# A change to a kernel

A Trainium2 kernel in raw Bass. Each change is traced through the code before it is run; then its result is given, and at the end why.

## The inputs

From the reference program:

~~~python
D_MODEL = 1024
BATCH = 1
SEQ = 2048
DEPTH = 1
M_HEADS = 4
M_DH = D_MODEL // 8
M_W = M_HEADS * M_DH
M_CHUNK = 64
CONV_K = 4
F_HEADS = 8
F_DH = D_MODEL // 16
F_W = F_HEADS * F_DH
Q_BLOCK = 128
D_MIX = M_W + F_W
EPS = 1e-6
SPLITS = (M_W, M_W, M_W, M_W, M_W, M_HEADS, M_HEADS,
          F_W, F_W, F_W, F_W, F_HEADS)
SPLIT_IDX = [int(s) for s in np.cumsum(SPLITS)[:-1]]
D_IN = int(sum(SPLITS))
kernel_name = "hymba_mlstm_fox_adaln_layer"
_drawn_inputs = setup_inputs
def setup_inputs(seed: int = 0) -> dict:
    key = jax.random.key(seed)
    ks = jax.random.split(key, 16)
    f32 = jnp.float32
    x = jax.random.normal(ks[0], (BATCH, SEQ, D_MODEL), f32)
    c = jax.random.normal(ks[1], (BATCH, D_MODEL), f32)
    norm_g = 1.0 + 0.02 * jax.random.normal(ks[2], (DEPTH, D_MODEL), f32)
    w_ada = 0.5 * D_MODEL ** -0.5 * jax.random.normal(ks[3], (DEPTH, D_MODEL, 3 * D_MODEL), f32)
    b_ada = 0.02 * jax.random.normal(ks[4], (DEPTH, 3 * D_MODEL), f32)
    w_in = D_MODEL ** -0.5 * jax.random.normal(ks[5], (DEPTH, D_MODEL, D_IN), f32)
    conv_w = CONV_K ** -0.5 * jax.random.normal(ks[6], (DEPTH, CONV_K, 2 * M_W), f32)
    conv_b = 0.01 * jax.random.normal(ks[7], (DEPTH, 2 * M_W), f32)
    b_igate = 0.1 * jax.random.normal(ks[8], (DEPTH, M_HEADS), f32)
    b_fgate_m = (jnp.linspace(3.0, 6.0, M_HEADS, dtype=f32)[None, :]
                 + 0.1 * jax.random.normal(ks[9], (DEPTH, M_HEADS), f32))
    mlstm_norm_g = 1.0 + 0.02 * jax.random.normal(ks[10], (DEPTH, M_W), f32)
    b_fgate_f = (jnp.linspace(1.0, 5.0, F_HEADS, dtype=f32)[None, :]
                 + 0.1 * jax.random.normal(ks[11], (DEPTH, F_HEADS), f32))
    fox_qnorm_g = 1.0 + 0.02 * jax.random.normal(ks[12], (DEPTH, F_DH), f32)
    fox_knorm_g = 1.0 + 0.02 * jax.random.normal(ks[13], (DEPTH, F_DH), f32)
    w_out = D_MIX ** -0.5 * jax.random.normal(ks[14], (DEPTH, D_MIX, D_MODEL), f32)
    return {"x": x, "c": c, "norm_g": norm_g, "w_ada": w_ada, "b_ada": b_ada,
            "w_in": w_in, "conv_w": conv_w, "conv_b": conv_b, "b_igate": b_igate,
            "b_fgate_m": b_fgate_m, "mlstm_norm_g": mlstm_norm_g, "b_fgate_f": b_fgate_f,
            "fox_qnorm_g": fox_qnorm_g, "fox_knorm_g": fox_knorm_g, "w_out": w_out}
def setup_inputs(seed=0):
    import zlib
    import numpy as np
    out = dict(_drawn_inputs(seed))
    spreads = {}
    factors = {'norm_g': 6.396,
     'b_ada': 2.937,
     'conv_b': 64.0,
     'b_igate': 64.0,
     'mlstm_norm_g': 29.023,
     'fox_qnorm_g': 8.0,
     'fox_knorm_g': 8.0}
    for name, (base, spread) in spreads.items():
        noise = np.random.default_rng([zlib.crc32(name.encode()), seed]).standard_normal(out[name].shape)
        drawn = base * np.exp(spread * noise) if base else spread * noise
        out[name] = __import__('jax').numpy.asarray(drawn.astype(out[name].dtype))
    for name, factor in factors.items():
        out[name] = (out[name] * factor).astype(out[name].dtype)
    return out
~~~

## The kernel

This version passes the check below. Parts that the changes do not touch are left out, as marked.

~~~python
import math
from contextlib import ExitStack
import concourse.bass as bass
from concourse import mybir
F32 = mybir.dt.float32
F32R = mybir.dt.float32r
ALU = mybir.AluOpType
ACT = mybir.ActivationFunctionType
AX_X = mybir.AxisListType.X
P = 128
D_MODEL = 1024
SEQ = 2048
EPS = 1e-6
KT = D_MODEL // P
TT = SEQ // P
NB = 512
TB = SEQ // NB
M_HEADS, M_DH = 4, 128
# ... lines 19 to 30 left out
PARAM_ROWS = ADA_ROWS + 3 * KT
CHUNK = 128
CHUNKS = SEQ // CHUNK
A_FV, A_MV, A_MO, A_MQ, A_MK, A_MZ, A_FZ = (i * M_HEADS for i in range(7))
# ... lines 35 to 41 left out
def modulate_and_project(nc, block, a, scratch, keep, fox):
    with ExitStack() as ctx:
        def sb(name, shape, dt=F32):
            return ctx.enter_context(nc.sbuf_tensor("a_" + name, shape, dt))
        def sem(name):
            return ctx.enter_context(nc.semaphore("a_" + name))
        params, qk_gain = keep["params"], keep["qk_gain"]
        w_land, w_hi, w_lo = keep["w_in_land"], keep["w_in_hi"], keep["w_in_lo"]
        h_hi = sb("h_hi", [P, KT, SEQ], F32R)
        with nc.sbuf_tensor("a_ada_rows", [P, KT, SEQ], F32) as ada_land:
            pass
        h_lo = sb("h_lo", [P, KT, SEQ], F32R)
# ... lines 54 to 60 left out
        with ExitStack() as late:
            def lsb(name, shape, dt=F32):
                return late.enter_context(nc.sbuf_tensor("a1_" + name, shape, dt))
            w_gates = lsb("w_gates", [P, KT, GATE_ROWS], F32R)
            u_copy, work, stage = keep["u_copy"], keep["work"], keep["stage"]
            ps_u = late.enter_context(nc.psum_tensor("a1_ps_u", [P, 2, TB, NB], F32))
# ... lines 67 to 69 left out
            ring = [u_copy[:, 0], u_copy[:, 1], work[:, :], stage[:, 1]]
            ON_ACT = 2
# ... lines 72 to 85 left out
            unused = [squares[:, :, :], h_hi[:, KT - 2:, SEQ - NB:]]
# ... lines 87 to 89 left out
            ps_first = ps_h + [ps_u[:, 0, b, :] for b in range(1, TB)]
# ... lines 91 to 157 left out
            stored = sem("stored")
# ... lines 159 to 169 left out
            G = M_HEADS
# ... lines 171 to 173 left out
            END = 9 * G
            assert END == U_TILES and G % 2 == 0
            PARTS = [slice(0, (TB - 1) * NB), slice((TB - 1) * NB, SEQ)]
            fox["after"] = {"u_psum": u_psum, "half_free": half_free, "stored": stored, "w_split": w_split,
# ... lines 178 to 180 left out
            def _(sp):
# ... lines 182 to 202 left out
                        for q in range(2, len(PIECES)):
                            load_piece(q)
                    if i == 3:
                        load_w(1, F_Q + P)
                def load_ada(k):
                    sp.dma_start(stage[:, 1, k % 2 * D_MODEL:(k % 2 + 1) * D_MODEL],
                                 a["w_ada"][0, k * P:(k + 1) * P, 2 * D_MODEL:]).then_inc(ada_landed[k % 2], 16)
                for first, count, column in LOADS:
                    if first == TURN + G:
                        sp.wait_ge(stored, (TURN + 1) * 16)
                        load_ada(0)
                        load_ada(1)
                        for i in range(count):
                            if 2 <= i + 1 < KT:
                                sp.wait_ge(gate_added, i)
                                load_ada(i + 1)
                            sp.wait_ge(w_split, first + i - 1)
                            load_w(i % 2, column + i * P)
                        continue
                    with sp.Fori(0, count // 2) as n:
                        for par in range(2):
                            sp.wait_ge(w_split, n * 2 + par + first - 1)
                            load_w(par, (n * 2 + par) * P + column)
                sp.wait_ge(gate_added, KT)
                sp.dma_start(scratch["gate"], gate_sum).then_inc(gate_stored, 16)
                sp.wait_ge(stored, (TURN + 1) * 16)
                load_fox_q(sp, scratch, fox, 0, 1)
                sp.wait_ge(gate_stored, 16)
                load_fox_k(sp, scratch, fox, 0, 1)
                sp.wait_ge(gates_stored, 4 * 16)
                sp.wait_ge(w_split, END)
                for c in range(2):
                    load_fox_neg_f(sp, scratch, fox, 0, c)
# ... lines 236 to 241 stand in the diff
                pool.memset(head_mean[:, :].bitcast(F32), 0.0).then_inc(zeroed, 1)
                pool.memset(gate_bias[:, :], 0.0).then_inc(zeroed, 1)
                pool.memset(one[:, :], 1.0).then_inc(zeroed, 1)
                pool.memset(keep["mask"][:, :], 0.0).then_inc(zeroed, 1)
                pool.wait_ge(zeroed, 5)
                pool.affine_select(out=ident[:, :], in_=ident[:, :], compare_op=ALU.not_equal, fill=1.0, base=0,
                                   pattern=[[-1, P]], channel_multiplier=1).then_inc(ident_ready, 1)
                pool.dma_start(par_rows[0:32, :], a["conv_w"][0].rearrange("k (j p) -> (k j) p", p=P)).then_inc(param_landed, 16)
                pool.dma_start(par_rows[32:40, :], a["conv_b"].rearrange("b (j p) -> (b j) p", p=P)).then_inc(param_landed, 16)
                for h in range(HEADS_IN_TILE):
                    part = slice(h * F_DH, (h + 1) * F_DH)
                    pool.dma_start(par_rows[40:41, part], a["fox_qnorm_g"][:, :]).then_inc(param_landed, 16)
                    pool.dma_start(par_rows[41:42, part], a["fox_knorm_g"][:, :]).then_inc(param_landed, 16)
                pool.dma_start(par_rows[42:46, :],
                               a["mlstm_norm_g"].rearrange("b (j p) -> (b j) p", p=P)).then_inc(param_landed, 16)
                for i, row in enumerate((a["b_ada"][0:1, D_MODEL:2 * D_MODEL], a["b_ada"][0:1, 0:D_MODEL], a["norm_g"])):
                    pool.dma_start(par_rows[ADA_ROWS + i * KT:ADA_ROWS + (i + 1) * KT, :],
                                   row.rearrange("b (j p) -> (b j) p", p=P)).then_inc(param_landed, 16)
                for row, heads, name in ((ROW_I, M_HEADS, "b_igate"), (ROW_F, M_HEADS, "b_fgate_m"),
                                         (ROW_FF, F_HEADS, "b_fgate_f")):
                    pool.dma_start(gate_bias[row:row + heads, :], a[name].rearrange("b h -> h b")).then_inc(param_landed, 16)
                pool.affine_select(out=keep["mask"][:, :], in_=keep["mask"][:, :], compare_op=ALU.is_ge, fill=MASKED, base=0,
                                   pattern=[[-1, P]], channel_multiplier=1).then_inc(mask_ready, 1)
                for h in range(HEADS_IN_TILE):
                    part = slice(h * F_DH, (h + 1) * F_DH)
                    pool.wait_ge(ident_ready, h + 1)
                    pool.memset(head_mean[part, part].bitcast(F32), 1.0 / F_DH).then_inc(ident_ready, 1)
                pool.wait_ge(ident_ready, 1 + HEADS_IN_TILE)
                pool.wait_ge(finished, 1 + 2)
                pool.dma_start(scratch["gate_rows"], stage[0:GATE_ROWS, 0, :]).then_inc(stored, 16)
                def store(out, j, sb_view):
                    pool.wait_ge(finished, j + 4)
                    pool.dma_start(out, sb_view).then_inc(stored, 16)
                with pool.Fori(0, (TURN - NORM)) as n:
                    store(scratch["qkT"][:, bass.ds(n * P, P), :].rearrange("s p c -> p s c"), n + NORM, stage[:, :, :])
                def store_array(j):
                    store(scratch["arrays"][(j - TURN) * P:(j - TURN + 1) * P, :], j, stage[:, 0, :])
# ... lines 279 to 287 left out
                pool.wait_ge(stored, (TURN + 2) * 16)
                pool.wait_ge(cleared, 6)
                for kind, row, heads in ((FF, ROW_FF, F_HEADS), (F, ROW_F, M_HEADS), (I, ROW_I, M_HEADS)):
                    for buf, first in ((pre, row), (pre_low, row + ROW_LOW)):
# ... lines 292 to 326 left out
                with pool.Fori(2 * G, END - TURN - 1) as n:
                    store(scratch["arrays"][bass.ds(n * P, P), :], n + TURN, stage[:, 0, :])
                def store_last_tile():
                    for i, cols in enumerate(PARTS):
                        store(scratch["arrays"][(END - TURN - 1) * P:(END - TURN) * P, cols], END - 1 + i, stage[:, 0, cols])
                fox["store_last_tile"] = store_last_tile
            @block.vector
            def _(dve):
# ... lines 335 to 354 left out
                def split_h(b, k):
                    at = b * KT + k
                    cols = slice(b * NB, (b + 1) * NB)
                    dve.wait_ge(modulated_ready, at + 1)
                    dve.tensor_copy(h_hi[:, k, cols], modulated[:, k % 2]).then_inc(h_hi_ready, 1)
                    dve.wait_ge(h_hi_ready, at + 1)
                    dve.tensor_sub(h_lo[:, k, cols], modulated[:, k % 2], h_hi[:, k, cols].bitcast(F32)
# ... lines 362 to 378 left out
                for n, (row, first, count) in enumerate(((ROW_I, 0, M_HEADS), (ROW_F, M_HEADS, M_HEADS),
                                                         (ROW_FF, 2 * M_HEADS, F_HEADS))):
                    part = wg_land[:, :, first:first + count]
                    hi = w_gates[:, :, row:row + count]
                    dve.tensor_copy(hi, part).then_inc(wg_split, 1)
                    dve.wait_ge(wg_split, 2 + 2 * n)
                    dve.tensor_sub(w_gates[:, :, row + ROW_LOW:row + ROW_LOW + count], part, hi.bitcast(F32)
# ... lines 386 to 398 left out
                for b in range(TB):
                    for k in range(KT):
                        split_h(b, k)
                        if 0 < b < TB - 1 and k in (2, 5):
# ... lines 403 to 405 left out
                dve.wait_ge(gates_taken, TB)
# ... lines 407 to 415 left out
                with dve.Fori(0, (TURN - NORM) // 2) as n:
                    for par in range(2):
# ... lines 418 to 420 left out
                        for b in range(TB):
                            cols = slice(b * NB, (b + 1) * NB)
                            dve.wait_ge(means_psum, j * TB + b)
                            dve.tensor_copy(squares[:, 0], work[:, cols]).then_inc(squares_hi, 1)
                            dve.wait_ge(squares_hi, j * TB + b + 1)
                            dve.tensor_sub(squares[:, 1], work[:, cols], squares[:, 0].bitcast(F32)).then_inc(squares_split, 1)
                        dve.wait_ge(root_ready, 2 * j + 2)
                        dve.scalar_tensor_tensor(out=u_copy[:, par, :], in0=u_copy[:, par, :],
# ... lines 429 to 431 left out
                        dve.wait_ge(stored, (j + 1) * 16)
                        dve.tensor_copy(stage[:, 0, :].bitcast(F32R), u_copy[:, par, :]).then_inc(stage_hi, 1)
                        dve.wait_ge(stage_hi, j + 1)
                        dve.tensor_sub(stage[:, 1, :].bitcast(F32R), u_copy[:, par, :],
                                       stage[:, 0, :]).then_inc(finished, 1)
                def turned(par, n, j):
                    begin(par, n, j)
                    dve.wait_ge(post_psum, j - TURN + 1)
                    dve.wait_ge(stored, (j + 1) * 16)
# ... lines 441 to 507 left out
                for kind, factor in ((0, 1.0), (1, float(M_DH) ** -0.5)):
                    with dve.Fori(0, G // 2) as n:
                        for par in range(2):
# ... lines 511 to 514 left out
                            for s in range(1, CONV_K):
                                dve.scalar_tensor_tensor(
                                    out=work[:, s:], in0=u_copy[:, par, 0:SEQ - s],
# ... lines 518 to 523 left out
                            dve.wait_ge(stored, (j + 1) * 16)
                            dve.scalar_tensor_tensor(out=stage[:, 0, :], in0=work[:, :], scalar=factor,
                                                     in1=stage[:, 1, :], op0=ALU.mult, op1=ALU.mult).then_inc(finished, 1)
                def silu(par, n, j, split):
                    begin(par, n, j, split)
                    dve.wait_ge(sigmoid_ready, j - CONV + 1)
                    dve.wait_ge(stored, (j + 1) * 16)
# ... lines 531 to 533 left out
                with dve.Fori(0, (END - SILU) // 2 - 1) as n:
                    for par in range(2):
                        silu(par, n + SILU // 2, n * 2 + par + SILU, True)
                silu(0, 0, END - 2, False)
                def last_silu(i):
                    cols = PARTS[i]
                    if i == 0:
                        dve.wait_ge(stored, END * 16)
                    dve.wait_ge(sigmoid_ready, END - 1 - CONV + 1 + i)
                    dve.tensor_mul(stage[:, 0, cols], flat(1)[:, cols], work[:, cols]).then_inc(finished, 1)
                fox["last_silu"] = last_silu
            @block.tensor
            def _(pe):
                def project(par, j, hi, lo, post=(), blocks=range(TB), between={}):
                    for k in range(KT):
# ... lines 549 to 551 left out
                        for b in blocks:
                            cols = slice(b * NB, (b + 1) * NB)
                            passes += [(b, hi, h_hi, cols), (b, hi, h_lo, cols)]
                        for b in blocks:
                            passes.append((b, lo, h_hi, slice(b * NB, (b + 1) * NB)))
                        for i, (b, w, h, cols) in enumerate(passes):
                            ins = pe.matmul(ps_u[:, par, b, :], w[:, k, :], h[:, k, cols], start=(k == 0 and i < 2 * len(blocks) and h is h_hi),
# ... lines 559 to 569 left out
                def head_means(par, j, tokens):
                    for t in tokens:
                        b, part = divmod(t, TT // TB)
                        if part < 2:
                            if part == 0:
                                pe.wait_ge(squares_split, j * TB + b + 1)
# ... lines 576 to 584 left out
                def turned(par, j, tokens):
                    if 0 in tokens:
                        pe.wait_ge(u_copied, j + 1)
                    turn(par, u_copy[:, par], tokens)
# ... lines 589 to 594 left out
                def turn_x(b, k):
                    at = b * KT + k
                    if k == 0:
                        ready = x_scaled_act if b < ON_ACT else x_scaled
                        pe.wait_ge(ready, (b + 1 if b < ON_ACT else b + 1 - ON_ACT) * G_PAIRS * 2)
# ... lines 600 to 608 left out
                def first_products(b):
                    cols = slice(b * NB, (b + 1) * NB)
                    pe.wait_ge(split_done, (b + 1) * KT)
                    pe.wait_ge(w_split, 1)
                    for k in range(KT):
                        for w, h in ((w_hi, h_hi), (w_hi, h_lo), (w_lo, h_hi)):
                            last = k == KT - 1 and w is w_lo
                            ins = pe.matmul(ps_u[:, 0, b, :], w[:, 0, k, :], h[:, k, cols],
                                            start=(k == 0 and w is w_hi and h is h_hi), stop=last)
                            if last and b == TB - 1:
# ... lines 619 to 624 left out
                    for k in range(KT):
                        for h in (h_hi, h_lo):
                            ins = pe.matmul(ps_gates[0:GATE_ROWS], w_gates[:, k, :], h[:, k, cols],
# ... lines 628 to 641 left out
                for b in range(TB + 1):
                    products = first_products(b - 1) if b else iter(())
                    for k in range(KT):
                        if b < TB and (b or k >= ahead):
# ... lines 646 to 656 left out
                with pe.Fori(0, (END - CONV) // 2 - 1) as n:
                    tile(1, n * 2 + 1 + CONV)
                    tile(0, n * 2 + 2 + CONV)
                pe.wait_ge(w_split, END)
                pe.wait_ge(half_free, END)
                def last_tile(between):
                    project(1, END - 1, w_hi[:, 1], w_lo[:, 1], (), range(TB - 1), between)
                    project(1, END - 1, w_hi[:, 1], w_lo[:, 1], (), range(TB - 1, TB))
                fox["last_tile"] = last_tile
            @block.scalar
            def _(act):
                def copy(par, j, func=ACT.Copy):
                    act.wait_ge(u_psum, j + 2)
                    act.wait_ge(finished, j + 2)
                    return act.activation(u_copy[:, par, :], flat(par), func)
# ... lines 672 to 705 left out
                for b in range(TB):
                    for k in range(KT):
                        modulate(b, k)
                        if 0 < b < TB - 1 and k in (1, 4):
# ... lines 710 to 712 left out
                take_gates(TB - 1)
                act.wait_ge(gates_taken, TB)
# ... lines 715 to 720 left out
                with act.Fori(0, (TURN - NORM) // 2) as n:
                    for par in range(2):
# ... lines 723 to 726 left out
                        act.wait_ge(means_psum, (j + 1) * TB)
# ... lines 728 to 750 left out
                act.wait_ge(gate_added, KT)
                with act.Fori(0, G) as n:
                    for par in range(2):
                        i = n * 2 + par
                        copy(par, i + CONV)
                        act.wait_ge(finished, i + CONV + 3)
                        act.activation(work[:, :], flat(par), ACT.Identity,
                                       bias=params[:, bass.ds(i + CONV_K * 2 * G, 1)],
                                       scale=params[:, bass.ds(i + (CONV_K - 1) * 2 * G, 1)]).then_inc(conv_started, 1)
                        act.wait_ge(tap_done, (i + 1) * (CONV_K - 1))
                        act.activation(stage[:, 1, :], work[:, :], ACT.Sigmoid).then_inc(sigmoid_ready, 1)
                def sigmoid(par, j, i, cols):
                    act.wait_ge(u_psum, j + 2 + i)
                    act.wait_ge(finished, j + 3)
                    act.activation(work[:, cols], flat(par)[:, cols], ACT.Sigmoid).then_inc(sigmoid_ready, 1)
                with act.Fori(0, (END - SILU) // 2 - 1) as n:
                    for par in range(2):
                        sigmoid(par, n * 2 + par + SILU, 0, slice(0, SEQ))
                sigmoid(0, END - 2, 0, slice(0, SEQ))
                def last_sigmoid(i):
                    sigmoid(1, END - 1, i, PARTS[i])
                fox["last_sigmoid"] = last_sigmoid
def load_fox_q(sp, scratch, fox, pair, J):
    sp.dma_start(fox["q"][J].bitcast(F32), scratch["qkT"][:, pair * P:(pair + 1) * P, J * NB:(J + 1) * NB].rearrange(
        "s p c -> p s c")).then_inc(fox["landed"][J], 16)
def load_fox_k(sp, scratch, fox, pair, c):
    rows = slice(F_W + pair * P, F_W + (pair + 1) * P)
    sp.dma_start(fox["k"][c].bitcast(F32), scratch["qkT"][:, rows, c * NB:(c + 1) * NB].rearrange(
        "s p c -> p s c")).then_inc(fox["landed"][c], 16)
def load_fox_neg_f(sp, scratch, fox, pair, c):
    sp.dma_start(fox["neg_f"][c], scratch["f_negF"][pair * HEADS_IN_TILE:(pair + 1) * HEADS_IN_TILE, c * NB:(c + 1) * NB]
                 .unsqueeze(0).broadcast_to([P, HEADS_IN_TILE, NB])).then_inc(fox["landed"][c], 16)
FOX_LANDED = 3 * 16
def load_fox_v(sp, scratch, fox, half, pair):
# ... lines 785 to 793 stand in the diff
        def sb(name, shape, dt=F32):
            return ctx.enter_context(nc.sbuf_tensor("f_" + name, shape, dt))
        def psum(name, shape):
            return ctx.enter_context(nc.psum_tensor("f_" + name, shape, F32))
        def sem(name):
            return ctx.enter_context(nc.semaphore("f_" + name))
        QT = NB // P
        GROUPS = TT // QT
        HP = HEADS_IN_TILE
        PAIRS = F_HEADS // HP
        SLOTS = 2
        T_BANKS = 3
        HI, LO = range(2)
        q_in, k_in, neg_f, v_tok, gate_z = (fox[name] for name in ("q", "k", "neg_f", "v_tok", "gate_z"))
        landed, v_landed, z_landed = fox["landed"], fox["v_landed"], fox["z_landed"]
        W_LAND = KT * D_MODEL
        BLOCK2 = (GROUPS - 1) * NB
        IN_W = W_LAND // BLOCK2
        REST = (HP * QT - IN_W) * BLOCK2
        after = fox["after"]
        probs_tail = keep["u_copy"]
        tail = probs_tail[:, :, :].rearrange("p h t -> p (h t)")
        FIRST_HEAD = P * QT * (QT + 1) // 2
        rests = [sb(f"probs_rest{i}", [P, REST]) for i in range(2)]
        def heads(view):
            return view.rearrange("p (h c) -> p h c", h=HP)
        stage_1 = keep["stage"][:, 1]
        probs_t = [sb("probs_t", [P, HP, NB])[:, :, :], heads(keep["work"][:, HP * NB:2 * HP * NB])]
        inv_wide = stage_1[:, 3 * NB:4 * NB].rearrange("p (r h d) -> p r h d", r=QT, h=HP)
        y_out = keep["stage"][:, 0, 0:2 * NB].rearrange("p (i c) -> p i c", i=2)
        part_max, neg_max, row_sum = keep["part_max"], keep["neg_max"], keep["row_sum"]
        inv_sum = sb("inv_sum", [P, QT, HP])
        ident, mask = keep["ident"], keep["mask"]
        other = sb("probs_other", [P, W_LAND])
# ... lines 828 to 835 left out
        ps_o = psum("ps_o", [P, NB])
# ... lines 837 to 839 left out
        logits_begun = sem("logits_begun")
        max_ready = sem("max_ready")
        exp_ready = sem("exp_ready")
        t_psum = sem("t_psum")
        copied_by_act = sem("copied_by_act")
        taken_by_dve = sem("taken_by_dve")
        pv_done = sem("pv_done")
        inv_ready = sem("inv_ready")
        wide_ready = sem("wide_ready")
        y_ready = sem("y_ready")
        y_stored = [sem(f"y_stored{i}") for i in range(2)]
        w_landed = sem("w_landed")
        assert HP == 2 and GROUPS == 4 and IN_W * BLOCK2 <= W_LAND
        def probs(n, J, h, r, cols):
            if J == 3 and r == 0:
                return probs_tail[:, h, cols]
            if (n, J) == (0, 0):
                first = h * FIRST_HEAD + P * r * (r + 1) // 2
                return tail[:, first + cols.start:first + cols.stop]
            region = (n + (J == 2)) % 2
            width = (J + 1) * NB
            row = {0: h * QT + r, 1: h * QT + r, 2: h * QT + r, 3: (r - 2) * HP + h if r > 1 else h}[J]
            in_rest = J == 0 or (J == 2 and row >= IN_W) or (J == 3 and r == 1)
            first = (row - IN_W if J == 2 and in_rest else row) * width
            return (rests if in_rest else mains)[region][:, first + cols.start:first + cols.stop]
        def key_tiles(J):
            return QT * (J + 1)
        def columns_of(J, kt):
            return max(0, kt - QT * J) * P
        STEPS = [(n, J, kt) for n in range(PAIRS) for J in range(GROUPS) for kt in range(key_tiles(J))]
        CHUNKS_OF = [(n, J, r, c, NB if c < J else (r + 1) * P, c == J)
                     for n in range(PAIRS) for J in range(GROUPS) for r in range(QT) for c in range(J + 1)]
        PER_PAIR = len(STEPS) // PAIRS
# ... lines 873 to 878 stand in the diff
        def on_vector(use):
            kind, n, J, kt, h = use
            return kind == "inverse" or (h == 1 and (J == GROUPS - 1 or kt % 2 == 1))
        TAKEN = []
        for use in USES:
            TAKEN.append(sum(on_vector(x) == on_vector(use) for x in USES[:len(TAKEN) + 1]))
        def taken(eng, u):
            if u >= 0:
                eng.wait_ge(taken_by_dve if on_vector(USES[u]) else copied_by_act, TAKEN[u])
        def group_index(n, J):
            return n * GROUPS + J
        def step_index(n, J, kt):
            return STEPS.index((n, J, kt))
        def rows_before(n, J):
            return group_index(n, J) * QT * HP
        POINTS = [(-1, QT), (2.5, 12), (8.5, 24), (18.5, 40)]
        for n in range(1, PAIRS):
            at = (n - 1) * PER_PAIR
            POINTS += [(at + 24, n * PER_PAIR), (at + 36, n * PER_PAIR + 12), (at + 38, n * PER_PAIR + 12),
                       (at + 58.5, (n + 1) * PER_PAIR)]
        def produced(s):
            if s >= POINTS[-1][0]:
                return POINTS[-1][1]
            (s0, c0), (s1, c1) = next(pair for pair in zip(POINTS, POINTS[1:]) if pair[0][0] <= s < pair[1][0])
            return min(c1, c0 + 2 * math.ceil((c1 - c0) * (s - s0) / (s1 - s0) / 2))
        def share(s):
            return range(produced(s - 1), produced(s))
        ROWS = [(m, (n, J, r, h, c * NB + width)) for m, (n, J, r, c, width, last) in enumerate(CHUNKS_OF) if last
                for h in range(HP)]
        first_rows = HP * QT
        EXPS, at = [], first_rows
        for s in range(len(STEPS)):
            following = STEPS[s + 1][:2] if s + 1 < len(STEPS) and STEPS[s + 1][2] == 0 else None
# ... lines 912 to 918 stand in the diff
                at += 1
            EXPS.append(here)
        assert at == len(ROWS) and produced(-1) == QT
        @block.sync
# ... lines 923 to 929 stand in the diff
                if c == 3:
                    sp.wait_ge(after["stored"], (U_TILES + 2) * 16)
                load_fox_neg_f(sp, scratch, fox, 0, c)
                if c == 2:
                    for J in range(1, GROUPS):
                        load_fox_z(sp, scratch, fox, 0, J)
            load_fox_v(sp, scratch, fox, 1, 0)
            def store_y(n, J):
                sp.wait_ge(y_ready, group_index(n, J) + 1)
                sp.dma_start(scratch["yT"][n * P:(n + 1) * P, J * NB:(J + 1) * NB],
                             y_out[:, J % 2, :]).then_inc(y_stored[J % 2], 16)
            def all_logits_of(n, J):
                sp.wait_ge(s_used, HP * (n * PER_PAIR + sum(QT * (i + 1) for i in range(J + 1))))
            for n in range(PAIRS):
# ... lines 944 to 949 stand in the diff
                    for J in range(3):
                        all_logits_of(n, J)
                        load_fox_q(sp, scratch, fox, n + 1, J)
                    all_logits_of(n, 3)
                    for c in range(GROUPS):
                        load_fox_k(sp, scratch, fox, n + 1, c)
                        load_fox_neg_f(sp, scratch, fox, n + 1, c)
                    load_fox_q(sp, scratch, fox, n + 1, 3)
                else:
                    sp.wait_ge(t_psum, USE_OF["probs", n, 3, 0, 0])
                    sp.dma_start(w_land[:, :, :], a["w_out"][0].rearrange("(k p) n -> p k n", p=P)).then_inc(w_landed, 16)
                store_y(n, 2)
                if more:
                    load_fox_z(sp, scratch, fox, n + 1, 2)
                    sp.wait_ge(pv_done, step_index(n, 3, TT // 2 - 1) + 1)
                    load_fox_v(sp, scratch, fox, 0, n + 1)
                store_y(n, 3)
                if more:
                    load_fox_z(sp, scratch, fox, n + 1, 3)
                    sp.wait_ge(pv_done, step_index(n, 3, TT - 1) + 1)
                    load_fox_v(sp, scratch, fox, 1, n + 1)
            for i in range(2):
                sp.wait_ge(y_stored[i], PAIRS * GROUPS // 2 * 16)
            sp.wait_ge(w_landed, 16)
        @block.gpsimd
        def _(pool):
            pool.wait_ge(fox["mask_ready"], 1)
            for n in range(PAIRS):
                for J in range(GROUPS):
                    pool.wait_ge(landed[J], (n + 1) * FOX_LANDED)
                    for r in range(QT):
                        at = group_index(n, J) * QT + r
                        if (n, J, r) == (0, 1, QT - 1):
# ... lines 983 to 990 left out
            pool.wait_ge(after["stored"], (U_TILES + 2) * 16)
            pool.wait_ge(after["gates_stored"], 4 * 16)
        @block.tensor
        def _(pe):
# ... lines 995 to 1027 left out
            def product(s, n, J, kt):
                for h in range(HP):
                    taken(pe, USE_OF["probs", n, J, kt, h])
                for half in range(2):
                    if kt == half * TT // 2 and J == kt // QT:
                        pe.wait_ge(v_landed[half], (n + 1) * 16)
                if kt == 0 and s:
                    pe.wait_ge(y_ready, group_index(n, J))
# ... lines 1036 to 1038 left out
                for h in range(HP):
                    ins = pe.matmul(ps_o[h * F_DH:(h + 1) * F_DH, first:], v_tok[:, kt, h, :],
# ... lines 1041 to 1047 left out
            fox["last_tile"]({4: lambda: first_scores(range(0, SLOTS)), 6: lambda: first_scores(range(SLOTS, produced(-1)))})
# ... lines 1049 to 1059 left out
        def _(dve):
            def logits(m):
                n, J, r, c, width, last = CHUNKS_OF[m]
                keys = slice(c * NB, c * NB + width)
                bias = diagonal(n, J, r) if last else neg_f[c]
                if last:
                    dve.wait_ge(diagonal_ready, LAST_CHUNK.index(m) // QT * (2 * QT - 1) + 2 * r + 1)
                for h in range(HP):
                    dve.wait_ge(s_psum, HP * m + h + 1)
                    dve.sem_inc(logits_begun, 1)
                    dve.tensor_tensor_reduce(out=probs(n, J, h, r, keys), in0=ps_s[:, m % SLOTS, h, 0:width],
                                             in1=bias[:, h, 0:width], scale=1.0, scalar=MASKED, op0=ALU.add,
                                             op1=ALU.max, accum_out=part_max[:, J, h, r, c:c + 1]
                                             ).then_inc(s_used, 1)
                if last:
                    for h in range(HP):
                        dve.wait_ge(s_used, HP * m + h + 1)
                        dve.tensor_reduce(neg_max[:, J, h, r:r + 1], part_max[:, J, h, r, 0:c + 1], axis=AX_X,
                                          op=ALU.max, negate=True).then_inc(max_ready, 1)
            def copies(s):
                n, J, kt = STEPS[s]
                for h in range(HP):
                    u = USE_OF["probs", n, J, kt, h]
                    if on_vector(USES[u]):
                        first = columns_of(J, kt)
                        dve.wait_ge(t_psum, u + 1)
                        if s >= 2:
                            dve.wait_ge(pv_done, s - 1)
                        dve.tensor_copy(probs_t[s % 2][:, h, first:], ps_t[:, u % T_BANKS, first:]
                                        ).then_inc(taken_by_dve, 1)
            def invert(n, J):
                dve.wait_ge(exp_ready, rows_before(n, J) + QT * HP)
                dve.reciprocal(inv_sum[:, :, :], row_sum[:, J]).then_inc(inv_ready, 1)
                dve.wait_ge(inv_ready, group_index(n, J) + 1)
                dve.tensor_copy(inv_wide[:, :, :, :], inv_sum[:, :, :].unsqueeze(3).broadcast_to([P, QT, HP, F_DH])
                                ).then_inc(wide_ready, 1)
# ... lines 1096 to 1103 stand in the diff
                taken(dve, USE_OF["inverse", n, J, None, None])
                if group_index(n, J) == 0:
# ... lines 1106 to 1112 stand in the diff
                fox["last_silu"](i)
            copies(0)
            for s, (n, J, kt) in enumerate(STEPS):
                if kt == 0 and s:
                    output(*STEPS[s - 1][:2])
                for m in share(s):
                    logits(m)
                if kt == 0:
                    invert(n, J)
                if s + 1 < len(STEPS):
                    copies(s + 1)
                if kt == INV_AT - 1:
                    gate(n, J)
            output(*STEPS[-1][:2])
        @block.scalar
        def _(act):
            act.preload_act_table(ACT.Exp)
            def exponential(n, J, r, h, width):
                act.wait_ge(max_ready, rows_before(n, J) + r * HP + h + 1)
                row = probs(n, J, h, r, slice(0, width))
                act.activation(row, row, ACT.Exp, bias=neg_max[:, J, h, r:r + 1],
                               accum_out=row_sum[:, J, r, h:h + 1]).then_inc(exp_ready, 1)
            def copies(s):
                n, J, kt = STEPS[s]
                for h in range(HP):
                    u = USE_OF["probs", n, J, kt, h]
                    if not on_vector(USES[u]):
                        first = columns_of(J, kt)
                        act.wait_ge(t_psum, u + 1)
                        if s >= 2:
                            act.wait_ge(pv_done, s - 1)
                        act.activation(probs_t[s % 2][:, h, first:], ps_t[:, u % T_BANKS, first:], ACT.Copy
                                       ).then_inc(copied_by_act, 1)
            for m in range(produced(-1)):
# ... lines 1147 to 1155 left out
            for s in range(len(STEPS)):
                due = s + 1 < len(STEPS) and STEPS[s + 1][2] == 0
                if due:
                    for row in EXPS[s]:
                        exponential(*row)
                if s + 1 < len(STEPS):
                    copies(s + 1)
                if not due:
                    for row in EXPS[s]:
                        exponential(*row)
def memory_heads_and_output(nc, a, scratch, keep, w_land, out):
    with ExitStack() as ctx:
        def sb(name, shape, dt=F32):
            return ctx.enter_context(nc.sbuf_tensor("m_" + name, shape, dt))
        def psum(name, shape):
            return ctx.enter_context(nc.psum_tensor("m_" + name, shape, F32))
        def sem(name):
            return ctx.enter_context(nc.semaphore("m_" + name))
# ... lines 1174 to 1253 left out
        y_ready = sem("y_ready")
# ... lines 1255 to 1263 left out
        stored = [sem(f"stored{i}") for i in range(2)]
        LOADS, LATE_LOADS, ROW_LOADS = 5, 2, 2
        block = ctx.enter_context(nc.Block())
        @block.sync
        def _(sp):
            def tile_rows(first, c):
                return scratch["arrays"][first * P:(first + H) * P, bass.ds(c * CHUNK, CHUNK)].rearrange(
# ... lines 1271 to 1283 left out
            def store(par, c):
                sp.wait_ge(added, c + 3)
                sp.dma_start(out[0, bass.ds(c * CHUNK, CHUNK), :], result[:, par, :]).then_inc(stored[par], 16)
            sp.dma_start(to_turn[:, :, :], scratch["to_turn"]).then_inc(turn_landed, 16)
            load(0, 0)
            for row, buf in (("m_decay", decay), ("m_prev", m_prev)):
                sp.dma_start(buf[:, :, :], scratch[row].unsqueeze(0).broadcast_to([P, H, CHUNKS])
# ... lines 1291 to 1315 left out
            for b in range(ON):
                cols = slice(b * NB, (b + 1) * NB)
                sp.wait_ge(last_added, b + 1)
                sp.dma_start(out[0, SEQ - CHUNK:, cols], result[:, 1, cols]).then_inc(last_stored, 16)
            sp.wait_ge(stored[0], 16 + CHUNKS // 2 * 16)
            sp.wait_ge(stored[1], 16 + (CHUNKS // 2 - 1) * 16)
            sp.wait_ge(last_stored, ON * 16)
        @block.gpsimd
        def _(pool):
# ... lines 1325 to 1333 left out
            for par in range(2):
                pool.sem_inc(stored[par], 16)
# ... lines 1336 to 1339 left out
            def add(par, n, c):
                pool.wait_ge(out_taken, c + 2)
                pool.wait_ge(x_landed[par], (n + 1) * 16)
                pool.wait_ge(stored[par], (n + 1) * 16)
# ... lines 1344 to 1422 left out
        def _(dve):
# ... lines 1424 to 1485 left out
            def output(par, n, c):
# ... lines 1487 to 1497 left out
                ins.then_inc(y_ready, 1)
# ... lines 1499 to 1527 left out
            dve.wait_ge(stored[1], CHUNKS // 2 * 16)
            for b in range(ON):
                cols = slice(b * NB, (b + 1) * NB)
                dve.wait_ge(projected, CHUNKS + b)
                dve.tensor_mul(update[:, 1, cols], ps_out[:, b, :], gate[:, cols]).then_inc(out_taken, 1)
                dve.wait_ge(out_taken, 1 + CHUNKS + b)
                dve.tensor_add(result[:, 1, cols], update[:, 1, cols], x_in[:, 1, cols]).then_inc(last_added, 1)
        @block.scalar
        def _(act):
# ... lines 1537 to 1556 left out
            def high(par, n, c):
                act.wait_ge(y_ready, c + 1)
# ... lines 1559 to 1578 left out
def layer(nc, a, out):
    def dram(name, shape):
        return nc.dram_tensor("scratch_" + name, shape, F32).ap()
    scratch = {
        "gate": dram("gate", (P, D_MODEL)),
        "gate_rows": dram("gate_rows", (GATE_ROWS, SEQ)),
        "qkT": dram("qkT", (2, 2 * F_W, SEQ)),
        "arrays": dram("arrays", (7 * M_W, SEQ)),
        "f_negF": dram("f_negF", (F_HEADS, SEQ)),
        "m_G": dram("m_G", (M_HEADS, SEQ)),
        "m_prev": dram("m_prev", (M_HEADS, CHUNKS)),
        "m_decay": dram("m_decay", (M_HEADS, CHUNKS)),
        "to_turn": dram("to_turn", (M_HEADS * CHUNKS, 3, CHUNK)),
        "f_end": dram("f_end", (F_HEADS, CHUNKS)),
        "f_before": dram("f_before", (F_HEADS, CHUNKS)),
        "b_end": dram("b_end", (M_HEADS, CHUNKS)),
        "g_end": dram("g_end", (M_HEADS, CHUNKS)),
        "yT": dram("yT", (F_W, SEQ)),
    }
    with ExitStack() as ctx:
        keep = {
            "params": ctx.enter_context(nc.sbuf_tensor("params", [P, PARAM_ROWS], F32)),
            "gate_cols": ctx.enter_context(nc.sbuf_tensor("gate_cols", [P, 3, M_HEADS, CHUNKS], F32)),
            "eps": ctx.enter_context(nc.sbuf_tensor("eps", [P, 1], F32)),
            "qk_gain": ctx.enter_context(nc.sbuf_tensor("qk_gain", [P, 2 * M_HEADS], F32)),
        }
        for name in ("param_landed", "stored"):
            keep[name] = ctx.enter_context(nc.semaphore(name))
        keep["w_in_land"] = ctx.enter_context(nc.sbuf_tensor("w_in_land", [P, 2, KT, P], F32))
        for name in ("w_in_hi", "w_in_lo"):
            keep[name] = ctx.enter_context(nc.sbuf_tensor(name, [P, 2, KT, P], F32R))
        fox = {"landed": [ctx.enter_context(nc.semaphore(f"fox_landed{i}")) for i in range(TB)]}
        with ExitStack() as outer:
            def osb(name, shape, dt=F32):
                return outer.enter_context(nc.sbuf_tensor(name, shape, dt))
            for name, shape in (("ident", [P, P]), ("mask", [P, P]), ("part_max", [P, TB, HEADS_IN_TILE, NB // P, TB]),
                                ("neg_max", [P, TB, HEADS_IN_TILE, NB // P]), ("row_sum", [P, TB, NB // P, HEADS_IN_TILE]),
                                ("u_copy", [P, 2, SEQ]), ("work", [P, SEQ]), ("stage", [P, 2, SEQ])):
                keep[name] = osb(name, shape)
            keep["squares"] = osb("squares", [P, 2, NB], F32R)
            with nc.sbuf_tensor("k_1", [P, 2, NB], F32R) as k_1:
                pass
            keep["modulated"] = osb("modulated", [P, 2, NB])
            block = outer.enter_context(nc.Block())
            def halves(view):
                return view.rearrange("p k n -> p (k n)").rearrange("p (i c) -> p i c", i=2)
# ... lines 1625 to 1630 stand in the diff
                fox[name].append(osb(f"{name}_{len(fox[name])}", [P, 2, NB], dt)[:, :, :])
            fox["neg_f"].append(keep["stage"][:, 0, 2 * NB:].rearrange("p (h c) -> p h c", h=HEADS_IN_TILE))
# ... lines 1633 to 1639 stand in the diff
    import numpy as _np
    import concourse.bacc as _bacc
    from concourse import mybir as _mybir
    from concourse.bass_utils import run_bass_kernel_spmd as _run
    nc = _bacc.Bacc("TRN2", target_bir_lowering=False, num_devices=1)
    arrays, aps = {}, {}
    for name in _INS:
        arr = _np.ascontiguousarray(inputs[name])
        arrays["in_" + name] = arr
        aps[name] = nc.dram_tensor("in_" + name, arr.shape, _mybir.dt.from_np(arr.dtype), kind="ExternalInput").ap()
    out = nc.dram_tensor("out_0", (1, SEQ, D_MODEL), F32, kind="ExternalOutput").ap()
    layer(nc, aps, out)
    r = _run(nc, [arrays], core_ids=[0])
    return r.results[0]["out_0"]
~~~

## The check

Each version is built for the chip and then run in the instruction-level simulator with its race detector on. The run must end, and the outputs must be finite and agree with the reference within bounds. A version can fail by a data race, a semaphore race, a deadlock, NaN or inf, wrong values, a read of memory that it has not written, or a refusal by the build. The simulator fills memory that was never written with NaN and refuses most reads of bytes that still belong to an earlier tile.

## Change 1, to the kernel above

~~~diff
--- before.py
+++ after.py
@@ -236,6 +236,9 @@
                 sp.wait_ge(u_psum, END)
                 load_fox_q(sp, scratch, fox, 0, 0)
                 load_fox_k(sp, scratch, fox, 0, 0)
+                sp.wait_ge(stored, (END - 2) * 16)
+                load_fox_z(sp, scratch, fox, 0, 0)
+                sp.wait_ge(fox["z_landed"][0], 16)
             @block.gpsimd
             def _(pool):
                 pool.memset(ident[:, :], 0.0).then_inc(zeroed, 1)
@@ -785,9 +788,11 @@
     cols = slice(half * SEQ // 2, (half + 1) * SEQ // 2)
     sp.dma_start(fox["v_tok"][:, :, :, :].rearrange("p t h d -> p (t h d)")[:, cols],
                  scratch["arrays"][(A_FV + pair) * P:(A_FV + pair + 1) * P, cols]).then_inc(fox["v_landed"][half], 16)
+def fox_z(fox, pair, J):
+    return fox["first_z"] if (pair, J) == (0, 0) else fox["gate_z"][:, J * NB:(J + 1) * NB]
 def load_fox_z(sp, scratch, fox, pair, J):
     cols = slice(J * NB, (J + 1) * NB)
-    sp.dma_start(fox["gate_z"][:, cols], scratch["arrays"][(A_FZ + pair) * P:(A_FZ + pair + 1) * P, cols]
+    sp.dma_start(fox_z(fox, pair, J), scratch["arrays"][(A_FZ + pair) * P:(A_FZ + pair + 1) * P, cols]
                  ).then_inc(fox["z_landed"][J == TB - 1], 16)
 def forgetting_heads(nc, block, a, scratch, keep, fox, w_land):
     with ExitStack() as ctx:
@@ -873,6 +878,7 @@
         LAST_CHUNK = [m for m, chunk in enumerate(CHUNKS_OF) if chunk[-1]]
         assert len(CHUNKS_OF) == len(STEPS)
         INV_AT = 2
+        WIDEST = SEQ + P
         USES = [use for n, J, kt in STEPS for use in
                 [("probs", n, J, kt, 0), ("probs", n, J, kt, 1)] + ([("inverse", n, J, None, None)] if kt == INV_AT else [])]
         USE_OF = {use: u for u, use in enumerate(USES)}
@@ -912,7 +918,7 @@
             here = []
             while at < len(ROWS):
                 m, row = ROWS[at]
-                ready = m < produced(s - 1) and len(here) < 2
+                ready = m < produced(s - 1) and len(here) < 2 and sum(x[-1] for x in here) + row[-1] <= WIDEST
                 if not (ready or (following is not None and row[:2] == following)):
                     break
                 here.append(row)
@@ -923,7 +929,7 @@
         def _(sp):
             sp.wait_ge(after["u_psum"], U_TILES + 2)
             load_fox_v(sp, scratch, fox, 0, 0)
-            load_fox_z(sp, scratch, fox, 0, 0)
+            sp.wait_ge(v_landed[0], 16)
             for c in range(2, GROUPS):
                 load_fox_q(sp, scratch, fox, 0, c)
                 load_fox_k(sp, scratch, fox, 0, c)
@@ -944,6 +950,8 @@
                 more = n + 1 < PAIRS
                 for J in range(2):
                     store_y(n, J)
+                    if (n, J) == (0, 0):
+                        sp.wait_ge(z_landed[0], 3 * 16)
                     if more:
                         load_fox_z(sp, scratch, fox, n + 1, J)
                 if more:
@@ -1096,8 +1104,11 @@
             def gate(n, J):
                 u = USE_OF["inverse", n, J, None, None]
                 dve.wait_ge(t_psum, u + 1)
-                dve.wait_ge(z_landed[J == TB - 1], (n + 1) * (16 if J == TB - 1 else 3 * 16))
-                z = gate_z[:, J * NB:(J + 1) * NB]
+                if (n, J) == (0, 0):
+                    dve.wait_ge(z_landed[0], 16)
+                else:
+                    dve.wait_ge(z_landed[J == TB - 1], (n + 1) * (16 if J == TB - 1 else 3 * 16))
+                z = fox_z(fox, n, J)
                 dve.tensor_mul(z, ps_t[:, u % T_BANKS, :], z).then_inc(taken_by_dve, 1)
             def output(n, J):
                 dve.wait_ge(pv_done, step_index(n, J, key_tiles(J) - 1) + 1)
@@ -1106,7 +1117,7 @@
                     dve.wait_ge(after["stored"], (U_TILES + 2) * 16)
                 if group_index(n, J) >= 2:
                     dve.wait_ge(y_stored[J % 2], group_index(n, J) // 2 * 16)
-                dve.tensor_mul(y_out[:, J % 2, :], ps_o[:, :], gate_z[:, J * NB:(J + 1) * NB]).then_inc(y_ready, 1)
+                dve.tensor_mul(y_out[:, J % 2, :], ps_o[:, :], fox_z(fox, n, J)).then_inc(y_ready, 1)
             for m in range(produced(-1)):
                 logits(m)
             for i in range(2):
@@ -1625,6 +1636,8 @@
             fox["q"] = [halves(keep["w_in_hi"][:, 0]), keep["squares"][:, :, :], halves(keep["w_in_hi"][:, 1])]
             fox["k"] = [halves(keep["w_in_lo"][:, 0]), k_1[:, :, :], halves(keep["w_in_lo"][:, 1])]
             fox["neg_f"] = [halves(keep["w_in_land"][:, c]) for c in range(2)]
+            fox["first_z"] = keep["u_copy"][:, 1, 3 * NB:]
+            fox["z_landed"] = [outer.enter_context(nc.semaphore(f"z_landed{i}")) for i in range(2)]
             modulate_and_project(nc, block, a, scratch, keep, fox)
             w_land = outer.enter_context(nc.sbuf_tensor("w_land", [P, KT, D_MODEL], F32))
             for name, dt in (("q", F32R), ("k", F32R), ("neg_f", F32)):
@@ -1633,7 +1646,6 @@
             fox["v_tok"] = osb("v_tok", [P, TT, HEADS_IN_TILE, F_DH])
             fox["gate_z"] = osb("gate_z", [P, SEQ])
             fox["v_landed"] = [outer.enter_context(nc.semaphore(f"v_landed{i}")) for i in range(2)]
-            fox["z_landed"] = [outer.enter_context(nc.semaphore(f"z_landed{i}")) for i in range(2)]
             forgetting_heads(nc, block, a, scratch, keep, fox, w_land)
         memory_heads_and_output(nc, a, scratch, keep, w_land, out)
 def kernel(**inputs):
~~~

### Trace

1. Hunks in order.
 - H1: at the end of phase one, SP gains `sp.wait_ge(stored, (END - 2) * 16)`, `load_fox_z(sp, scratch, fox, 0, 0)` and a wait on `z_landed[0]`.
 - H2: `fox_z` sends (0,0) to `fox["first_z"]` and all other uses to `gate_z`.
 - H3, H4: `WIDEST = SEQ + P` = 2176 bounds the summed width of the exponentials taken as `ready` into one entry of `EXPS`.
 - H5: SP drops the old (0,0) load and gains `sp.wait_ge(v_landed[0], 16)`.
 - H6: SP waits `z_landed[0]` at 48 after `store_y(0, 0)`.
 - H7, H8: `gate` and `output` use `fox_z`, and gate (0,0) waits for 16 only.
 - H9, H10: `first_z = u_copy[:, 1, 3 * NB:]`, and the `z_landed` semaphores are allocated before `modulate_and_project`.

2. H1, the DRAM source: does 34*16 mean that the z tile is stored? `load_fox_z` for (0,0) reads rows from `A_FZ*P`, and A_FZ = 6*4 = 24. `arrays` holds 7*M_W rows, or 28 tiles, indexed j - TURN. With END = 36 and the last tile at END-TURN-1 = 27, TURN is 8. The z tile is therefore j = 32. `stored` gets 16 from `gate_rows` and 16 per tile. The constant `(U_TILES + 2) * 16` fits: 1 + 36 tiles + 1 for the split last tile = 38. After tile 32 the count is 1 + 33 = 34, which is (END-2). The value is exact.

3. Can partial increments from a later store fill 34*16? The Trainium skill's DMA page warns that two DMAs in flight on one semaphore make an intermediate count ambiguous. The store of tile 33 waits for `finished` at 33+4. `silu` for j = 33 first executes `dve.wait_ge(stored, (j + 1) * 16)` = 34*16. No increment of tile 33 can exist until 34*16 is already complete, so the wait has one meaning.

4. Can SP stall there for ever? All weight loads of `LOADS` were issued before, and `sp.wait_ge(w_split, END)` has already passed. `u_psum` at END is reached at tile 34, since `copy` treats tile j as ready at j+2. The store of tile 32 needs only DVE, ACT and Pool, with no later SP instruction. The wait on `z_landed[0]` follows its own DMA. No cycle.

5. H9, the destination: is `u_copy[:, 1, 1536:2048]` free at that time? In flat columns this is 3584..4095. `sigmoid` writes `work`, and `last_silu` reads `flat(1)` and `work`. `u_copy` is filled by `copy(par, i + CONV)` and read by the convolution taps, which precede the SILU tiles in both the DVE and ACT programs. `stored` at 34*16 follows DVE's `finished` for a SILU tile, which lies after all convolution work. The body of the repeated `silu` is left out, as are the Pool gate-scan buffers; the printed lines show no other user of these columns between the convolution taps and this load.

6. Do the first probabilities hit `first_z`? For (0,0) the place is `h * FIRST_HEAD + P * r * (r + 1) // 2`, with FIRST_HEAD = 128*4*5/2 = 1280. The worst end is h=1, r=3: 1280 + 768 + 512 = 2560, below 3584. Disjoint.

7. What of `if J == 3 and r == 0: return probs_tail[:, h, cols]`? For h=1 the row covers columns 0..1663 of `u_copy[:, 1]`, so 1536..1663 do overlap `first_z`. The overlapping chunk is (0,3,0,c=3), with m = 4+8+12+3 = 27. From the points (8.5, 24) and (18.5, 40): produced(9) = 24 + 2*ceil(0.4) = 26, and produced(10) = 24 + 2*ceil(1.2) = 28. DVE writes chunk 27 in step 10. The last use of `first_z` is `output(0, 0)`, issued by DVE at s = 4. Between them `copies` waits on `t_psum` and `logits` on `s_psum`; PE's product at s = 4 executes `pe.wait_ge(y_ready, group_index(n, J))` = 1, the increment that `output(0, 0)` makes on completion. PE's exact interleaving is partly left out, but PE's increments of `s_psum` and `pv_done` after that wait, which DVE waits for before chunk 27, order this pair, a read followed by a write six steps later. The overlap is dead by then.

8. H7: does gate (0,0)'s wait of 16 have only one meaning? In H1, SP waits for 16 before issuing anything further, and the J=1,2 loads stand later in the same SP program. 16 is reached by the first load alone. Gate (0,0) runs at kt = INV_AT-1 = 1, s = 1. It multiplies a PSUM operand by an SBUF one, so only one tensor input is in PSUM. `output` reads the result after `taken(dve, USE_OF["inverse", ...])`, which orders the read after the in-place write.

9. H6: counts on `z_landed[0]`. Pair 0 contributes 16 early plus 32 from J=1,2, total 48; J=3 goes to `z_landed[1]`. Gates (0,1) and (0,2) wait for 48. Formerly gate (0,0) waited for 48 and so covered SP's next load through `y_ready`. With the 16 wait that cover is gone, so a pair 1 load could have filled the 48. The new `sp.wait_ge(z_landed[0], 3 * 16)` comes before `load_fox_z(sp, scratch, fox, 1, 0)` and closes this. Pair 1: the gate waits for 96, and its three loads give 96; pair 2's first load follows `store_y(1, 0)`, hence gate (1,0). Pair 3 ends at 192. Counts agree.

10. Can H6 hang? The J=1,2 loads were issued in the c == 2 trip, long before `store_y(0, 0)`, and need no later SP work. They write `gate_z` columns 512.. after `u_psum` at 38, later in SP order than the removed load stood. `gate_z[:, 0:NB]` is first written by pair 1's load and first read by gate (1,0) after 96, so no unwritten read occurs.

11. H5: `v_landed[0]` receives exactly one 16 before `load_fox_v(sp, scratch, fox, 0, 1)`, which comes much later. The wait only delays the following loads. The c == 3 wait on `stored` at 38*16 depends on DVE's `last_silu` and Pool's last stores; `last_silu` precedes gate (0,0) in DVE's program, so DVE is not waiting for those loads there.

12. H4: can the bound drop a row or break an assert? The widest row is 2048 <= 2176, so a single ready row always fits. Rows held back are taken by `row[:2] == following` at the last step before their group. Each earlier group has been flushed by then, so `at` can stand on no older row; the last group is flushed before its own start, and `at == len(ROWS)` holds. Row order is unchanged, so `rows_before` and `exp_ready` counts stay right.

13. Could late exponentials deadlock? At s = 3 ACT holds the rest of group (0,1), and waits for `max_ready`. DVE's logits up to produced(3) >= 12 cover all of J=0,1 and do not wait for those exponentials. For J=3, produced(23) = 40 at the due step. `invert` comes at kt = 0 of the new group, after ACT's flush in the preceding step. Progress holds.

14. H2, H10: `first_z` and `z_landed` are set before `modulate_and_project`, so the names exist when H1 is traced, and the (0,0) branch does not touch `gate_z`. The view and source are both [128, 512]. No SBUF is added; the two semaphores merely live longer, and the total count cannot be formed.

15. Weighing: no printed line gives a fault. The riskiest access is the DMA into `first_z`, which shares 128 columns with a later probability row; the chain of waits from `output(0, 0)` at s = 4 to chunk 27 at s = 10 closes it. The moved semaphore threshold is closed by H6. What remains uncertain is an unseen user of `u_copy`. Forecast: it passes.

Verdict before the run: it passes the check (chance of passing: 87 in 100).

### Result

The version passed the check. It also gave the right result on a Trainium2 chip.

## Why change 1 passed

A near version failed with a semaphore race:

~~~text
SemaphoreRace: DVE (I-6486) waits for semaphore $106 z_landed0 >= 48, which can be met by SP (I-2567) (incremented it to 32), SP (I-2568) (incremented it to 48) and also by SP (I-2568) (incremented it to 48), SP (I-2577) (incremented it to 64): on hardware the wait may pass after either.
~~~

From that version to this one:

~~~diff
--- before.py
+++ after.py
@@ -951,4 +951,6 @@
                 for J in range(2):
                     store_y(n, J)
+                    if (n, J) == (0, 0):
+                        sp.wait_ge(z_landed[0], 3 * 16)
                     if more:
                         load_fox_z(sp, scratch, fox, n + 1, J)
~~~

The riskiest point is `z_landed[0]`, on which three loads of each pair count. The changed `gate` waits for 16 at (0, 0), while gates (0, 1) and (0, 2) still wait for 48. The kernel before the change waited for 48 at gate (0, 0). `y_ready`, and with it `store_y(0, 0)`, came only after that, so pair 1's first load could not be in flight beside pair 0's loads on `z_landed[0]`.

With 16 that cover is gone. The new `sp.wait_ge(z_landed[0], 3 * 16)` restores it on SP before `load_fox_z(sp, scratch, fox, 1, 0)`.

The near version lacks only that wait. Its message has DVE wait for 48, met by I-2567 and I-2568 (to 32 and 48) or by I-2568 and I-2577 (to 48 and 64). Likely I-2577 is pair 1's first load and I-6486 the wait of gate (0, 1) or (0, 2). I-2577 could fill the count while a pair 0 slice has not fully landed.

The deciding rule comes from the message and agrees with the Trainium skill's DMA page: DMAs in flight on one semaphore can meet a threshold before the intended one has landed.

The buffer also holds: `output(0, 0)` at s = 4 reads `first_z` before chunk 27 overwrites 128 of its columns at s = 10.

The trace in hindsight. The forecast was right. Step 9 decided it: 16 plus 32 gives 48, and it named both the lost cover and the line that restores it, exactly where the near version fails. Step 7's recount also holds: produced(9) = 26 and produced(10) = 28, so chunk 27 falls in step 10. 

Step 5 rested on left-out lines for other users of `u_copy`, and step 7 partly on left-out PE code. The pass, on the chip as well, shows no fault from either in these runs. Step 12's bound of 2176 against a widest row of 2048 is confirmed by the code itself.

To carry over. When a first wait on a shared DMA semaphore is lowered from the full count to a partial one, check which later loads on that semaphore were held back only through that wait, and whether another wait now holds them.
